# A change to a kernel

A Trainium2 kernel in Tile. Each change is traced through the code before it is run; then its result is given, and at the end why.

## The inputs

From the reference program:

~~~python
D_MODEL = 1024
BATCH = 1
SEQ = 1024
DEPTH = 1
HEAD_DIM = 64
POOL_WINDOWS = (2, 4, 8, 16)
POOL_GROUPS = 4
POOL_GROUP_DIM = D_MODEL // 16
POOL_WIDTH = POOL_GROUPS * POOL_GROUP_DIM
N_Q_HEADS = D_MODEL // 128
N_KV_HEADS = 2
Q_PER_KV = N_Q_HEADS // N_KV_HEADS
WINDOW = 128
ATTN_BLOCK = 128
ATTN_WIDTH = N_Q_HEADS * HEAD_DIM
KV_WIDTH = N_KV_HEADS * HEAD_DIM
CHUNK = 128
SGU_GROUPS = 4
SGU_GROUP_DIM = D_MODEL // 16
SGU_WIDTH = SGU_GROUPS * SGU_GROUP_DIM
N_BRANCHES = 3
IN_COLS = POOL_WIDTH + ATTN_WIDTH + 2 * KV_WIDTH + 2 * SGU_WIDTH + N_BRANCHES * D_MODEL
D_FF = 2816
CONV_WIDTH = 3
ROPE_THETA = 10000.0
EPS = 1e-6
kernel_name = "hybrid_pool_swa_sgu_convffn"
_first_inputs = setup_inputs
_narrow_inputs = setup_inputs
~~~

The reference program's inputs, by name, type and shape:

~~~text
x: float32 [1, 1024, 1024]
positions: int32 [1, 1024]
norm1: float32 [1, 1024]
w_in: float32 [1, 1024, 4608]
q_norm: float32 [1, 64]
k_norm: float32 [1, 64]
sinks: float32 [1, 8]
w_pool: float32 [1, 4, 64, 64]
pool_scale: float32 [1, 256]
sgu_v_norm: float32 [1, 64]
w_s: float32 [1, 4, 128, 128]
b_s: float32 [1, 4, 128]
w_proj_a: float32 [1, 256, 1024]
w_proj_b: float32 [1, 512, 1024]
w_proj_c: float32 [1, 256, 1024]
w_out: float32 [1, 1024, 1024]
norm2: float32 [1, 1024]
w_up: float32 [1, 1024, 5632]
conv_w: float32 [1, 3, 5632]
conv_b: float32 [1, 5632]
w_down: float32 [1, 2816, 1024]
~~~

## The kernel

This version passes the check below. Parts that the changes do not touch are left out, as marked.

~~~python
from contextlib import nullcontext
import concourse.bass as bass
import concourse.tile as tile
from concourse import mybir
F32 = mybir.dt.float32
F32R = mybir.dt.float32r
I32 = mybir.dt.int32
AF = mybir.ActivationFunctionType
ALU = mybir.AluOpType
AX = mybir.AxisListType
P = 128
S = 1024
D = 1024
T = 512
KD = D // P
NT = T // P
D_FF = 2816
NC_FF = D_FF // P
HD = 64
NQ = 8
EPS = 1e-6
NEG = -1.0e30
RT_D = 32.0
MAGIC = 12582912.0
TWO_PI_PARTS = (6.28125, 0.0019340515136718750, 1.2552365660667419e-06, 2.2851054714033646e-11)
PI_F = 3.1415925
C_ID, C_MASK, C_RC, C_FREQ, C_INVW = 0, 128, 384, 416, 448
C_N = 450
HK = KD // 2
KEPT = ("hh", "x", "sm2", "rs", "ss", "ssx", "raw", "w")
N_PRE = 7
def trunk_kernel(tc, x, positions, norm1, w_in, q_norm, k_norm, sinks, w_pool, pool_scale,
                 sgu_v_norm, w_s, b_s, w_proj_a, w_proj_b, w_proj_c, w_out, norm2,
                 w_up, conv_w, conv_b, w_down, cst_d, out, dbg=None, stop=None):
    nc = tc.nc
    act, dve, pe, pool, sp = nc.scalar, nc.vector, nc.tensor, nc.gpsimd, nc.sync
    x, out = x[0], out[0]
    w_in, w_pool, w_s, w_up, w_down = w_in[0], w_pool[0], w_s[0], w_up[0], w_down[0]
    w_proj_a, w_proj_b, w_proj_c, w_out = w_proj_a[0], w_proj_b[0], w_proj_c[0], w_out[0]
    def f(ap):
        return ap.bitcast(F32)
    def dump(name, ap):
        if dbg and name in dbg:
            sp.dma_start(dbg[name], ap)
    dp_cm = tc.tile_pool(name="spill", bufs=1, space=bass.MemoryType.DRAM)
    dp = dp_cm.__enter__()
    kp_cm = tc.tile_pool(name="keep", bufs=1)
    kp = kp_cm.__enter__()
    mp_cm = tc.tile_pool(name="main", bufs=1)
    mp = mp_cm.__enter__()
    psm_cm = tc.tile_pool(name="psm", bufs=1, space=bass.MemoryType.PSUM)
    psm = psm_cm.__enter__()
    uid = [0]
    def slot(tag, bufs, shape, dt, pl=None):
        uid[0] += 1
        return (pl or (kp if tag in KEPT else mp)).tile(shape, dt, tag=tag, name=f"{tag}_{uid[0]}", bufs=bufs)
    def mm_ps(shape=(P, T), dt=F32):
        return slot("mm", 4, list(shape), dt, psm)
    def at_ps(shape=(P, 2, T), dt=F32):
        return slot("at", 2, list(shape), dt, psm)
    def raw(shape):
        return slot("raw", 3, shape, F32)
    def sm2(n=T, dt=F32):
        return slot("sm2", 5, [P, n], dt)
    def t4(shape, dt=F32):
        return slot("t4", 8, shape, dt)
    def split(hi, lo, src):
        split.last = act.activation(hi, src, AF.Copy).ins
        dve.tensor_tensor(lo, src, f(hi), ALU.subtract)
    def split_scaled(hi, lo, src, s):
        act.activation(hi, src, AF.Copy, scale=s)
        dve.scalar_tensor_tensor(lo, src, s, f(hi), ALU.mult, ALU.subtract)
    cA = kp.tile([P, 128 + 16 + 176], F32, name="cA")
    ident = cA[:, 0:128]
    g1c, g2c = cA[:, 128:136], cA[:, 136:144]
    cvc = cA[:, 144:320]
    p1_cm = tc.tile_pool(name="ph1", bufs=1)
    p1 = p1_cm.__enter__()
    cst = p1.tile([P, C_N - 82], F32, name="cst")
    sp.dma_start(ident, cst_d[:, 0:128])
    ck = lambda a, n: cst[:, a - 128 : a - 128 + n]
    mask = ck(C_MASK, 256)
    xs = {}
    def load_x(t):
        xs[t] = [slot("x", 4, [P, D], F32) for _ in range(NT)]
        for i in range(NT):
            r = t * T + i * P
            sp.dma_start(xs[t][i], x[r : r + P, :])
    load_x(0)
    g1row = sm2(P)[0:22, :]
    for dst, src in ((0, norm1), (8, norm2), (16, pool_scale)):
        n = src.shape[1] // P
        sp.dma_start(g1row[dst : dst + n, :], src.rearrange("o (r c) -> (o r) c", c=P))
    sp.dma_start(g1row[18:22, :], b_s[0])
    cB = p1.tile([P, 6 + 8], F32, name="cB")
    pscale, bsc, posf = cB[:, 0:2], cB[:, 2:6], cB[:, 6:14]
    def newton(y, v, z):
        dve.tensor_scalar(y.bitcast(I32), v.bitcast(I32), -0.5, float(0x5F3759DF), ALU.mult, ALU.add)
        for it in range(3):
            dve.tensor_tensor(z, y, y, ALU.mult)
            dve.scalar_tensor_tensor(z, z, -0.5, v, ALU.mult, ALU.mult)
            dve.scalar_tensor_tensor(y, z, 1.5, y, ALU.add, ALU.mult)
    def rsqrt(ss, n, inv, mul=None, y=None):
        w = slot("rs", 4, [P, 3, 16], F32)
        v, y_, z = (w[:, j, 0:n] for j in range(3))
        y = y_ if y is None else y
        dve.tensor_scalar(v, ss, inv, EPS, ALU.mult, ALU.add)
        newton(y, v, z)
        if mul is not None:
            dve.tensor_scalar(y, y, mul, None, ALU.mult)
        return y
    clock = [0.0]
    tasks = []
    def tick():
        again = True
        while again:
            again = False
            for tk in list(tasks):
                if tk[0] <= clock[0] and tk in tasks:
                    step(tk)
                    again = True
    def step(tk):
        try:
            tk[0] = clock[0] + (next(tk[1]) or 0.0)
        except StopIteration:
            tasks.remove(tk)
    def spawn(gen, after=0.0):
        tk = [clock[0] + after, gen]
        tasks.append(tk)
        return tk
    def need(tk):
        while tk in tasks:
            step(tk)
    def three(ps, a, b, first, last, n=T):
        pe.matmul(ps, a(0), b(0), start=first, stop=False)
        pe.matmul(ps, a(0), b(1), start=False, stop=False)
        r = pe.matmul(ps, a(1), b(0), start=False, stop=last)
        clock[0] += 3 * n * 0.216 / 512
        return r
    def transposed(dst, k, srcs, gcol, ps):
        for i in range(NT):
            pe.transpose(ps[:, i * P : (i + 1) * P], srcs[i], ident)
        clock[0] += 0.45
        split_scaled(dst[k][:, 0, :], dst[k][:, 1, :], ps, gcol[:, k : k + 1])
    def sumsq(ss, i, j, src):
        junk = sm2()
        act.activation(junk, src, AF.Square, accum_out=ss[:, 2 * i + j : 2 * i + j + 1])
    def rstd_of(ss, i0, n):
        w = slot("rs", 4, [P, 3, 16], F32)
        v, y, z = (w[:, j, 0:n] for j in range(3))
        sv = ss.rearrange("p (i j) -> p i j", j=2)
        dve.scalar_tensor_tensor(v, sv[:, i0 : i0 + n, 0], D * EPS, sv[:, i0 : i0 + n, 1], ALU.add, ALU.add)
        newton(y, v, z)
        return y
    def norm_x(t, i):
        ss = slot("ss", 3, [P, 16], F32)[:, 0:8]
        sumsq(ss, 0, 0, xs[t][i][:, 0:T])
        if t == 0 and i == NT - 1:
            xh = xs[t][i][:, T:]
            dve.tensor_tensor_reduce(sm2(), xh, xh, 1.0, 0.0, ALU.mult, ALU.add, ss[:, 1:2])
        else:
            sumsq(ss, 0, 1, xs[t][i][:, T:])
        rs = rstd_of(ss, 0, 1)
        return dve.tensor_scalar(xs[t][i], xs[t][i], rs, RT_D, ALU.mult, ALU.mult)
    def new_h():
        return [t[:, k] for t in [slot("hh", 2, [P, HK, 2, T], F32R) for _ in range(2)] for k in range(HK)]
    for i in range(NT):
        normed = norm_x(0, i)
    pa = mm_ps()
    pe.transpose(pa[:, 0:22], g1row, ident[0:22, 0:22])
    act.activation(cA[:, 128:144], pa[:, 0:16], AF.Copy)
    act.activation(cB[:, 0:6], pa[:, 16:22], AF.Copy)
    h = new_h()
    pst = [mm_ps() for _ in range(4)]
# ... lines 175 to 178 left out
    def tok_stream(w, c0, n, nk):
        spk = T // n
        for kb in range(0, nk, 2 * spk):
            rw = raw([P, 2 * spk, n])
            last_raw[0] = sp.dma_start(rw, w[kb * P : (kb + 2 * spk) * P, c0 : c0 + n].rearrange("(k p) c -> p k c", p=P))
            for s2 in range(2):
                wt = slot("wa", 3, [P, 2, spk, n], F32R, p1)
                split(wt[:, 0], wt[:, 1], rw[:, s2 * spk : (s2 + 1) * spk, :])
                yield [(lambda e, wt=wt, q=q: wt[:, e, q, :]) for q in range(spk)]
    class Stream:
        def __init__(self, w, c0, n, nk, behind=None):
            self.gen, self.n, self.nk, self.behind = tok_stream(w, c0, n, nk), n, nk, behind
            self.nxt = None
            self.take()
        def take(self):
            got = self.nxt
            with tc.issue_after(self.behind) if self.behind else nullcontext():
                self.nxt = next(self.gen, None)
            return got
    def tok_major(src, st, evac, ahead=None):
        n, nk = st.n, st.nk
        ps = [mm_ps() for _ in range(NT)]
        k, after = 0, None
        while k < nk:
            wts = st.take()
            if st.nxt is None and ahead:
                after = Stream(*ahead)
            for wt in wts:
                for i in range(NT):
                    three(ps[i][:, 0:n], lambda e: src[k][:, e, i * P : (i + 1) * P], wt, k == 0, k == nk - 1, n)
                k += 1
                if k < nk:
                    tick()
        for i in range(NT):
            evac(i, ps[i][:, 0:n])
        return after
    def w_gran(w, c0):
        rw = raw([P, KD, P])
        sp.dma_start(rw, w[:, c0 : c0 + P].rearrange("(k p) c -> p k c", p=P))
        hi = slot("w", 4, [P, KD, P], F32R)
        lo = slot("w", 4, [P, KD, P], F32R)
        split(hi, lo, rw)
        return (hi, lo)
    def chan_major(ps, wt, src):
        nk = len(src)
        for k in range(nk):
            r = three(ps, lambda e: wt[e][:, k, :], lambda e: src[k][:, e, :], k == 0, k == nk - 1)
            if k == 3:
                tick()
        tick()
        return r
    identr = p1.tile([P, P], F32R, name="identr")
    wpool = p1.tile([P, 2, 2, P], F32R, name="wpool")
    wsT = p1.tile([P, 2, 4, P], F32R, name="wsT")
    kT = p1.tile([P, 4, 5 * P], F32R, name="kT")
    vT = p1.tile([P, 5, 2, 2, HD], F32R, name="vT")
    tabs = p1.tile([P, 2, 2 * NT, 32], F32, name="tabs")
    hist = p1.tile([P, 2, 16], F32, name="hist")
    act.activation(identr, ident, AF.Copy)
    pool.memset(f(kT[:, :, 0:P]), 0.0)
    pool.memset(hist, 0.0)
    gains = p1.tile([P, 3, HD], F32, name="gains")
    sink_t = p1.tile([P, 4 * NQ], F32, name="sink_t")[:, 0:NQ]
    def setup_rope():
        with tc.issue_after(last_raw[0].ins):
            sp.dma_start(cst[:, 0 : C_N - 128], cst_d[:, 128:])
            posi = slot("sm2", 5, [8, P], I32)
            sp.dma_start(posi, positions.rearrange("o (r c) -> (o r) c", c=P))
            for i, src in enumerate((q_norm, k_norm, sgu_v_norm)):
                sp.dma_start(gains[:, i, :], src.partition_broadcast(P).rearrange("p o c -> p (o c)"))
            sp.dma_start(sink_t, sinks.partition_broadcast(P).rearrange("p o c -> p (o c)"))
        posf8 = sm2(P)[0:8, :]
        dve.tensor_copy(posf8, posi)
        pp = at_ps()[:, 0, :]
        pe.transpose(pp[:, 0:8], posf8, ident[0:8, 0:8])
        dve.tensor_copy(posf, pp[:, 0:8])
        rope_tables()
    def setup_rest():
        rowc = sm2(2 * P)
        cw = conv_w[0].rearrange("w (r c) -> (w r) c", c=P)
        cb = conv_b[0].rearrange("(r c) -> r c", c=P)
# ... lines 260 to 286 left out
        cs, sn = (tabs[:, q].rearrange("p b f -> p (b f)") for q in range(2))
# ... lines 288 to 300 left out
    def rope(dst, src, b0, nb, n):
        tmp = t4([P, 1024])[:, 0 : nb * n * HD].rearrange("p (b g d) -> p b g d", b=nb, g=n)
        cs, sn = (tabs[:, q, b0 : b0 + nb, :].unsqueeze(2).to_broadcast([P, nb, n, 32]) for q in range(2))
        for lo in (0, 32):
            dve.tensor_tensor(tmp[:, :, :, lo : lo + 32], src[:, :, :, 32 - lo : 64 - lo], sn, ALU.mult)
            dve.tensor_tensor(dst[:, :, :, lo : lo + 32], src[:, :, :, lo : lo + 32], cs, ALU.mult)
        m = lambda a, lo: a.rearrange("p b g d -> p (b g) d")[:, :, lo : lo + 32]
        dve.tensor_tensor(m(dst, 0), m(dst, 0), m(tmp, 0), ALU.subtract)
        dve.tensor_tensor(m(dst, 32), m(dst, 32), m(tmp, 32), ALU.add)
# ... lines 310 to 363 left out
        parts = (1,) if first else (0, 1)
        st = slot("st", 2, [P, 8, NQ], F32)
# ... lines 366 to 391 left out
        def flip(s):
            pt = at_ps([P, 2, 4, P])
            for c in parts:
                for hh in range(4):
                    pe.transpose(pt[:, c, hh, :], s[:, hh, c * P : (c + 1) * P], ident)
            clock[0] += 0.9
            pair = t4([P, 2, 4, P], F32R), t4([P, 2, 4, P], F32R)
            cs = slice(parts[0], 2)
            split(pair[0][:, cs], pair[1][:, cs], pt[:, cs])
            return pair
# ... lines 402 to 425 left out
        v3 = v.rearrange("p b (g c) -> p (b g) c", c=HD)
# ... lines 427 to 437 left out
        ps = at_ps([P, 4, 256])
# ... lines 439 to 446 left out
        ps = at_ps()
# ... lines 448 to 478 left out
    def h_ahead(t, dst):
        for i in range(NT):
            norm_x(t, i)
            yield 3
    def h_flip(t, dst):
        for k2 in range(0, KD, 2):
            ps = at_ps()
            for q in range(2):
                k = k2 + q
                transposed(dst, k, [xs[t][i][:, k * P : (k + 1) * P] for i in range(NT)], g1c, ps[:, q])
            yield 4
    def norm2_flip(x2, ss, dst, gap, psf, lead):
# ... lines 491 to 493 left out
        for j in range(2):
# ... lines 495 to 500 left out
            for k2 in range(0, 4, 2):
                ps = psf()
                for q in range(2):
                    kk = k2 + q
                    k = 4 * j + kk
                    transposed(dst, k, [xn[i][:, kk * P : (kk + 1) * P] for i in range(NT)], g2c, ps[q])
                    plain = sm2()
                    act.activation(plain, ps[q], AF.Copy, scale=g2c[:, k : k + 1])
                    sp.dma_start(h2d[k // 2][:, k % 2, :], plain)
                yield gap
    def up_raw(o, c):
        rw = raw([P, KD, P])
        c0 = o * D_FF + c * P
        sp.dma_start(rw, w_up[:, c0 : c0 + P].rearrange("(k p) c -> p k c", p=P))
        return rw
    def up_split(src, wt):
        split(wt[:, 0], wt[:, 1], src)
        return wt
    def up_early(c):
        g = up_raw(0, c)
        return {n: up_split(a, slot("w", 4, [P, 2, HK, P], F32R)) for n, a in (("P1", g[:, 0:HK, :]), ("P2", g[:, HK:, :]))}
    def proj_ac(n):
        cols = slice(n * P, n * P + P)
        rw = raw([P, 4, P])
        sp.dma_start(rw[:, 0:2, :], w_proj_a[:, cols].rearrange("(k p) c -> p k c", p=P))
        sp.dma_start(rw[:, 2:4, :], w_proj_c[:, cols].rearrange("(k p) c -> p k c", p=P))
        wp = slot("wp", 2, [P, 2, 4, P], F32R)
        split(wp[:, 0], wp[:, 1], rw)
        return wp
    def proj_b(n):
        cols = slice(n * P, n * P + P)
        rw = raw([P, 4, P])
        for g in range(2):
            sp.dma_start(rw[64 * g : 64 * g + 64, :, :], w_proj_b[256 * g : 256 * g + 256, cols].rearrange("(j d) c -> d j c", d=HD))
        wp = slot("wp", 2, [P, 2, 4, P], F32R)
        split(wp[:, 0], wp[:, 1], rw)
        return wp
    def gated(th, wp, k0, src):
        ps = mm_ps()
        nk = len(src)
        for k in range(nk):
            three(ps, lambda e: wp[:, e, k0 + k, :], src[k], k == 0, k == nk - 1)
        return ps
    x2, sss = [], []
    h2d = [dp.tile([P, 2, T], F32, name=f"h2d{k}") for k in range(4)]
    gd = [dp.tile([P, S], F32, name=f"gd{c}") for c in range(NC_FF)]
    mark = [None]
    spawn(setup_rest(), 24)
    st = Stream(w_in, 768, 256, KD, normed.ins)
    for t in range(2):
        kv = t4([P, NT, 256])
        qs = [t4([P, 2, T]) for _ in range(2)]
        st = tok_major(h, st, lambda i, ps: act.activation(kv[:, i, :], ps, AF.Copy), (w_in, 256, T, KD))
        if t == 0:
            setup_rope()
        kvt = spawn(kv_prep(t, kv))
        tick()
        st = tok_major(h, st, lambda i, ps: act.activation(qs[i // 2][:, i % 2, :], ps, AF.Copy), (w_in, 1024, T, KD))
        need(kvt)
        qa = slot("qa", 1, [P, NT, 1024], F32R)
# ... lines 561 to 568 left out
        def ev(i, ps):
            if i == 0:
                with tc.issue_after(split.last):
                    act.preload_act_table(AF.Gelu_apprx_tanh)
            act.activation(v[:, i, :], ps[:, 256:512], AF.Gelu_apprx_tanh)
            act.activation(u[:, i, :], ps[:, 0:256], AF.Gelu_apprx_tanh)
# ... lines 575 to 577 left out
        side = [spawn(sgu(u, v, sg))]
        tick()
        part = slot("part", 1, [P, KD, T], F32)
        mxs = [lambda q, m=m: m[:, q, :] for m in mx]
        sgs = [lambda q, m=m: m[:, q, :] for m in sg]
        qv = qa.rearrange("p b (e j q) -> p b e j q", e=2, j=4)
        ats = [lambda q, j=j: qv[:, :, q, j, :] for j in range(4)]
        pend = []
        att = []
        merged = []
        def finish_unit():
            kind, n, th, wp = pend.pop(0)
            if kind == 0:
                if n == 0:
                    need(side[1]), need(side[2])
                ps = gated(th, wp, 0, mxs)
                dve.scalar_tensor_tensor(part[:, n, :], th, 1.0, ps, ALU.add, ALU.mult)
            elif kind == 1:
                if n == 0:
                    need(side[0])
                ps = gated(th, wp, 2, sgs)
                dve.scalar_tensor_tensor(th, th, 1.0, ps, ALU.add, ALU.mult)
                dve.tensor_tensor(part[:, n, :], part[:, n, :], th, ALU.add)
            else:
                if n == 0:
# ... lines 603 to 606 left out
                dve.scalar_tensor_tensor(th, th, 1.0, ps, ALU.add, ALU.mult)
                dve.tensor_tensor(th, th, part[:, n, :], ALU.add)
                mg = merged[n]
                act.activation(mg[:, 0, :], th, AF.Copy, scale=0.5)
                mark[0] = dve.scalar_tensor_tensor(mg[:, 1, :], th, 0.5, f(mg[:, 0, :]), ALU.mult, ALU.subtract)
        wp = None
        for i, c0 in enumerate(units):
            if i + 1 < len(units):
                wn = w_gran(w_in, units[i + 1])
            else:
# ... lines 617 to 621 left out
            if i >= 2:
                kind, n = ((i - 2) % 2, (i - 2) // 2) if i < 18 else (2, i - 18)
                if kind != 1:
                    wp = proj_b(n) if kind == 2 else proj_ac(n)
            if i == 20 and t == 0:
                load_x(1)
                spawn(h_ahead(1, None))
            if i == 2:
                for q in qt:
                    need(q)
                for b in range(NT):
                    att.append(spawn(attention(t, b, qa, rqs), 4 + 24 * b))
            ps = mm_ps()
            chan_major(ps, wt, h)
            if i < 2:
                side.append(spawn(pooling(t, i, ps, mx)))
            else:
                th = slot("th", 3, [P, T], F32)
                act.activation(th, ps, AF.Tanh, scale=0.5)
                pend.append((kind, n, th, wp))
                if len(pend) > 1:
                    finish_unit()
            wt = wn
        while pend:
            finish_unit()
        while tasks:
            step(tasks[0])
        ss = slot("ssx", 2, [P, 32], F32)[:, 0:8]
        if t == 0:
            h = new_h()
            spawn(h_flip(1, h), 0.1)
        else:
            h2a = new_h()
            spawn(norm2_flip(x2[0], sss[0], h2a, 5, lambda: [a[:, q] for a in [at_ps()] for q in range(2)], 4))
        if t == 1:
            up0 = [up_early(c) for c in range(2)]
        for nh in range(2):
            def evo(i, ps, nh=nh):
                xh = x2t[i][:, nh * T : (nh + 1) * T]
                dve.tensor_tensor(xh, xh, ps, ALU.add)
                sumsq(ss, i, nh, xh)
                if nh == 1:
                    sp.dma_start(out[(t * NT + i) * P : (t * NT + i + 1) * P, :], x2t[i])
            ahead = (w_out, T, T, KD) if nh == 0 else (w_in, 768, 256, KD) if t == 0 else None
            st = tok_major(merged, st, evo, ahead)
        while tasks:
            step(tasks[0])
        x2.append(x2t)
        sss.append(ss)
    p1_cm.__exit__(None, None, None)
    psm_cm.__exit__(None, None, None)
    mp_cm.__exit__(None, None, None)
    ff_cm = tc.tile_pool(name="ff", bufs=1, reuse_waits="tile")
    ffp = ff_cm.__enter__()
    psb_cm = tc.tile_pool(name="psb", bufs=1, space=bass.MemoryType.PSUM, reuse_waits="tile")
    psb = psb_cm.__enter__()
    def bank():
        return slot("bk", 8, [P, T], F32, psb)
    def q_(shape, dt=F32):
        return slot("q", 13, shape, dt, ffp)
    def h_(shape, dt=F32):
        return slot("hq", 5, shape, dt, ffp)
    h_b22, h_t1, h_t2, h_t3, h_t4 = (h_([P, 2, HK, T], F32R) for _ in range(5))
    def halves(t):
        return lambda e, k: t[:, e, k, :]
    rhs = {"P1": lambda e, k: h2a[k][:, e, :], "P2": lambda e, k: h2a[HK + k][:, e, :], "P3": halves(h_b22),
           "P4": halves(h_t4), "P5": halves(h_t1), "P6": halves(h_t2), "P7": halves(h_t3)}
    def h_second():
        with tc.issue_after(mark[0].ins):
            rs = rstd_of(sss[1], 0, NT)
        for i in range(NT):
            dve.tensor_scalar(x2[1][i], x2[1][i], rs[:, i : i + 1], RT_D, ALU.mult, ALU.mult)
        yield 0.1
        b12, t1 = [], []
        for j in range(2):
            for hh in range(2):
                dst, first = q_([P, 2, T]), q_([P, 2, T])
                sp.dma_start(first, h2d[2 * j + hh])
                for q in range(2):
                    kk = 4 * j + 2 * hh + q
                    ps = bank()
                    for i in range(NT):
                        pe.transpose(ps[:, i * P : (i + 1) * P], x2[1][i][:, kk * P : (kk + 1) * P], ident)
                    clock[0] += 0.45
                    act.activation(dst[:, q, :], ps, AF.Copy, scale=g2c[:, kk : kk + 1])
                yield 0.1
                two = slice(2 * hh, 2 * hh + 2)
                if j == 0:
                    b12.append(dst), t1.append(first)
                    dve.tensor_tensor(first, dst, first, ALU.add)
                    split(h_t1[:, 0, two, :], h_t1[:, 1, two, :], first)
                else:
                    t2, t4 = q_([P, 2, T]), first
                    dve.tensor_tensor(t2, t1[hh], dst, ALU.subtract)
                    split(h_t2[:, 0, two, :], h_t2[:, 1, two, :], t2)
                    dve.tensor_tensor(b12[hh], b12[hh], dst, ALU.subtract)
                    split(h_t3[:, 0, two, :], h_t3[:, 1, two, :], b12[hh])
                    dve.tensor_tensor(t4, t4, t2, ALU.subtract)
                    split(h_t4[:, 0, two, :], h_t4[:, 1, two, :], t4)
                    split(h_b22[:, 0, two, :], h_b22[:, 1, two, :], dst)
                yield 0.1
    pre_d = [dp.tile([P, 2, T], F32, name=f"pre{c}") for c in range(N_PRE)]
    held = {}
    def up_prep(c, ws, names):
        g = up_raw(0, c)
        if names == PRE:
            yield
            for n, a in (("P1", g[:, 0:HK, :]), ("P2", g[:, HK:, :])):
                ws[n] = up_split(a, slot("w", 4, [P, 2, HK, P], F32R))
                yield
            return
        v = up_raw(1, c)
        if names == REST:
            st = held.setdefault(c, {})
            st["s"], st["ug"] = sm2(), q_([P, S])
            sp.dma_start(st["s"], pre_d[c][:, 0, :])
            sp.dma_start(st["ug"][:, 0:T], pre_d[c][:, 1, :])
        a11, a12, a21, a22 = g[:, 0:HK, :], g[:, HK:, :], v[:, 0:HK, :], v[:, HK:, :]
        sa, sb = q_([P, 2, HK, P]), q_([P, 2, HK, P])
        s1, s2, s3, s4 = sa[:, 0], sa[:, 1], sb[:, 0], sb[:, 1]
        yield
        pool.tensor_tensor(s1, a21, a22, ALU.add)
        pool.tensor_tensor(s2, s1, a11, ALU.subtract)
        pool.tensor_tensor(s3, a11, a21, ALU.subtract)
        pool.tensor_tensor(s4, a12, s2, ALU.subtract)
        for n in names:
            wt = slot("w", 4, [P, 2, HK, P], F32R) if n in ("P1", "P6", "P2") else q_([P, 2, HK, P], F32R)
            ws[n] = up_split({"P1": a11, "P2": a12, "P3": s4, "P4": a22, "P5": s1, "P6": s2, "P7": s3}[n], wt)
            yield
    def conv(u, c):
        col = lambda w: cvc[:, w * 44 + c : w * 44 + c + 1]
        y = slot("x", 4, [P, S], F32)
        act.activation(y, u, AF.Identity, bias=col(3), scale=col(2))
        yield y
        for w in (1, 0):
            n = 2 - w
            dve.scalar_tensor_tensor(y[:, n:], u[:, 0 : S - n], col(w), y[:, n:], ALU.mult, ALU.add)
            yield y
    def gate(c, ug, uv):
        for yv in conv(uv, NC_FF + c):
            yield
        for yg in conv(ug, c):
            yield
        act.activation(yg, yg, AF.Silu)
        dve.tensor_tensor(yg, yg, yv, ALU.mult)
        sp.dma_start(gd[c], yg)
    after = [iter(())]
    def up(c, names, ws, prep):
        st = held.setdefault(c, {})
        for n in names:
            start = n in ("P1", "P6", "P5")
            if start:
                st[n] = bank()
            ps = st["P1" if n in ("P1", "P2") else "P6" if n in ("P6", "P7", "P4") else "P5"]
            for k in range(HK):
                pe.matmul(ps, ws[n][:, 0, k, :], rhs[n](0, k), start=start and k == 0, stop=False, skip_group_check=True)
                pe.matmul(ps, ws[n][:, 0, k, :], rhs[n](1, k), start=False, stop=False, skip_group_check=True)
                pe.matmul(ps, ws[n][:, 1, k, :], rhs[n](0, k), start=False, stop=k == HK - 1, skip_group_check=True)
                clock[0] += 0.68
            if n == "P1":
                st["s"] = sm2()
                act.activation(st["s"], ps, AF.Copy)
                if names == PRE:
                    sp.dma_start(pre_d[c][:, 0, :], st["s"])
            elif n == "P2" and names == PRE:
                c11 = sm2()
                act.activation(c11, ps, AF.Copy)
                sp.dma_start(pre_d[c][:, 1, :], c11)
            elif n == "P2":
                st["ug"] = q_([P, S])
                act.activation(st["ug"][:, 0:T], ps, AF.Copy)
            elif n == "P6":
                st["v2"] = sm2()
                dve.tensor_tensor(st["v2"], st["s"], ps, ALU.add)
            elif n == "P7":
                st["v3"] = sm2()
                dve.tensor_tensor(st["v3"], st["s"], ps, ALU.add)
            elif n == "P5":
                st["uv"] = q_([P, S])
                dve.scalar_tensor_tensor(st["uv"][:, T:], st["v3"], -1.0, ps, ALU.mult, ALU.add)
            elif n == "P4":
                dve.tensor_tensor(st["uv"][:, 0:T], st["s"], ps, ALU.add)
            else:
                dve.scalar_tensor_tensor(st["ug"][:, T:], st["v2"], -1.0, ps, ALU.mult, ALU.add)
            tick()
            next(prep, None)
            next(after[0], None)
        if names == PRE:
            held.pop(c)
        else:
            for _ in after[0]:
                pass
            after[0] = gate(c, st["ug"], st["uv"])
            held.pop(c)
    PRE = ("P1", "P2")
    FULL = ("P1", "P6", "P2", "P7", "P5", "P4", "P3")
    REST = ("P6", "P7", "P5", "P4", "P3")
    turns = [(c, PRE) for c in range(N_PRE)] + [(c, REST if c < N_PRE else FULL) for c in range(NC_FF)]
    wss = up0 + [{} for _ in turns[2:]]
    preps = [iter(()) if i < 2 else up_prep(*turns[i][:1], wss[i], turns[i][1]) for i in range(len(turns))]
    spawn(h_second(), 0.1)
    for i, (c, names) in enumerate(turns):
        nxt = preps[i + 1] if i + 1 < len(turns) else iter(())
        next(nxt, None)
        if i == N_PRE:
            while tasks:
                step(tasks[0])
        up(c, names, wss[i], nxt)
        for _ in nxt:
            pass
    A11, A21, A12, A22, B11, B12, B21, B22 = range(8)
    parts = ((0, 6), (6, 11))
    ORDERS = (("P1", "P6", "P2", "P7", "P4", "P3", "P5"), ("P1", "P6", "P2", "P7", "P4", "P5", "P3"))
    raws, sums, ops = {}, {}, {}
    def two(r, a, b):
        return r[:, a : b + 1 : b - a, :]
    def load(q, which):
        e, o = 2 * q, 2 * q + 1
        for x in which:
            if x < B11:
                src = gd[e if x < A12 else o][:, (x % 2) * T : (x % 2) * T + T]
            else:
                f0 = (e if x < B21 else o) * P
                src = w_down[f0 : f0 + P, (x % 2) * T : (x % 2) * T + T]
            sp.dma_start(raws[q][:, x, :], src)
    def fetch(a, b):
        for j, q in enumerate(range(a, b)):
            raws[q] = slot("hh", 2, [P, 8, T], F32) if j in (0, 2) else h_([P, 8, T])
            sums[q] = {}
            load(q, (A11, B11))
        for q in range(a, b):
            load(q, (A21, A22, B12, B22))
        for q in range(a, b):
            load(q, (A12, B21))
    def operands(p, r, st):
        if p == "P1":
            src = two(r, A11, B11)
        elif p == "P6":
            st["1"], st["2"] = q_([P, 2, T]), q_([P, 2, T])
            dve.tensor_tensor(st["1"], two(r, A21, B12), two(r, A22, B11), ALU.add)
            dve.tensor_tensor(st["2"], st["1"], two(r, A11, B22), ALU.subtract)
            src = st["2"]
        elif p == "P2":
            src = two(r, A12, B21)
        elif p == "P7":
            src = q_([P, 2, T])
            dve.tensor_tensor(src, two(r, A11, B12), two(r, A21, B22), ALU.subtract)
        elif p == "P5":
            src = st["1"]
        else:
            j, a = (1, B21) if p == "P4" else (0, A12)
            d4 = q_([P, T])
            dve.tensor_tensor(d4, r[:, a, :], st["2"][:, j, :], ALU.subtract)
            src = (r[:, A22, :], d4) if p == "P4" else (d4, r[:, B22, :])
        hi, lo = slot("w", 4, [P, 2, T], F32R), slot("x", 4, [P, 2, T], F32R)
        if isinstance(src, tuple):
            for j in range(2):
                split(hi[:, j, :], lo[:, j, :], src[j])
        else:
            split(hi, lo, src)
        return hi, lo
    state = {}
    def put(i, dh, fill):
        o = raw([P, T])
        fill(o)
        pool.dma_start(out[i * P : (i + 1) * P, dh * T : (dh + 1) * T], o, accum_op=ALU.add)
    def evacuate(part, p, i, ps):
        if p == "P1" and i == 0:
            state["sv"] = h_([P, 8, T])
            state["v3"] = [sm2() for _ in range(NT)]
        s, v2, v3 = state["sv"][:, i, :], state["sv"][:, NT + i, :], state["v3"][i]
        c22 = lambda o: dve.scalar_tensor_tensor(o, v3, -1.0, ps, ALU.mult, ALU.add)
        c12 = lambda o: dve.scalar_tensor_tensor(o, v2, -1.0, ps, ALU.mult, ALU.add)
        last = p == ORDERS[part][-1]
        if p == "P1":
            act.activation(s, ps, AF.Copy)
        elif p == "P2":
            put(i, 0, lambda o: act.activation(o, ps, AF.Copy))
        elif p in ("P6", "P7"):
            dve.tensor_tensor(v2 if p == "P6" else v3, s, ps, ALU.add)
        elif p == "P4":
            put(NT + i, 0, lambda o: dve.tensor_tensor(o, s, ps, ALU.add))
        elif p == "P3" and not last:
            dve.tensor_tensor(v3, v3, ps, ALU.add)
        else:
            if last:
                put(i, 1, c12)
            if p == "P5":
                put(NT + i, 1, c22)
    todo = [(part, p, q) for part, (a, b) in enumerate(parts) for p in ORDERS[part] for q in range(a, b)]
    ahead = 3
    fetch(*parts[0])
    for _ in after[0]:
        pass
    for j in range(ahead):
        _, p, q = todo[j]
        ops[todo[j]] = operands(p, raws[q], sums[q])
    sets = {}
    for j, (part, p, q) in enumerate(todo):
        a, b = parts[part]
        start = q == a and p in ("P1", "P6", ORDERS[part][-2])
        if start:
            sets[p] = [bank() for _ in range(NT)]
        ps = sets["P1" if p in ("P1", "P2") else "P6" if p in ("P6", "P7", "P4") else ORDERS[part][-2]]
        if j + ahead < len(todo):
            pn, n, qn = todo[j + ahead]
            ops[todo[j + ahead]] = operands(n, raws[qn], sums[qn])
        hi, lo = ops.pop((part, p, q))
        for i in range(NT):
            ts = slice(i * P, (i + 1) * P)
            pe.matmul(ps[i], hi[:, 0, ts], hi[:, 1, :], start=start, stop=False, skip_group_check=True)
            pe.matmul(ps[i], hi[:, 0, ts], lo[:, 1, :], start=False, stop=False, skip_group_check=True)
            pe.matmul(ps[i], lo[:, 0, ts], hi[:, 1, :], start=False, stop=q == b - 1, skip_group_check=True)
            if q == b - 1:
                evacuate(part, p, i, ps[i])
        if p == "P3" and q == a and part + 1 < len(parts):
            fetch(*parts[part + 1])
    ff_cm.__exit__(None, None, None)
    kp_cm.__exit__(None, None, None)
    psb_cm.__exit__(None, None, None)
    dp_cm.__exit__(None, None, None)
_INS = ['x', 'positions', 'norm1', 'w_in', 'q_norm', 'k_norm', 'sinks', 'w_pool', 'pool_scale',
        'sgu_v_norm', 'w_s', 'b_s', 'w_proj_a', 'w_proj_b', 'w_proj_c', 'w_out', 'norm2',
        'w_up', 'conv_w', 'conv_b', 'w_down']
_OUTS = [((1, S, D), 'float32')]
def _constants():
    import numpy as np
    c = np.zeros((P, C_N), np.float32)
    c[:, C_ID : C_ID + P] = np.eye(P, dtype=np.float32)
    i, j = np.arange(P)[:, None], np.arange(P)[None, :]
    c[:, C_MASK : C_MASK + P] = np.where(j > i, 0.0, NEG)
    c[:, C_MASK + P : C_MASK + 2 * P] = np.where(j <= i, 0.0, NEG)
    t = np.arange(16)
    for jt in range(2):
        for half in range(2):
# ... lines 957 to 962 left out
def kernel(**inputs):
    import numpy as _np
    import concourse.bacc as _bacc
    from concourse.bass_utils import run_bass_kernel_spmd as _run
    nc = _bacc.Bacc("TRN2", target_bir_lowering=False, num_devices=1, dynamic_dma_scratch_size=1024)
    arrays, args = {}, []
    ins = {n: _np.ascontiguousarray(inputs[n]) for n in _INS}
    ins["cst"] = _constants()
    for name, a in ins.items():
        arrays[f"in_{name}_dram"] = a
        args.append(nc.dram_tensor(f"in_{name}_dram", a.shape, mybir.dt.from_np(a.dtype), kind="ExternalInput").ap())
    for i, (shape, dtype) in enumerate(_OUTS):
        dt = mybir.dt.from_np(_np.dtype(dtype))
        args.append(nc.dram_tensor(f"out_{i}_dram", shape, dt, kind="ExternalOutput").ap())
    with tile.TileContext(nc, schedule_with_timeline_sim=True) as tc:
        trunk_kernel(tc, *args)
    r = _run(nc, [arrays], core_ids=[0])
    return r.results[0]["out_0_dram"]
~~~

## The check

Each version is built for the chip and then run in the instruction-level simulator with its race detector on. The run must end, and the outputs must be finite and agree with the reference within bounds. A version can fail by a data race, a semaphore race, a deadlock, NaN or inf, wrong values, a read of memory that it has not written, or a refusal by the build. The simulator fills memory that was never written with NaN and refuses most reads of bytes that still belong to an earlier tile. Tile gives a tile its slot at its first write; tiles of one tag take their slots in the order in which the code first writes them, while other ready work may be reordered; a deadlock over slots is found when the kernel is built.

## Change 1, to the kernel above

~~~diff
--- before.py
+++ after.py
@@ -29,6 +29,8 @@
 HK = KD // 2
 KEPT = ("hh", "x", "sm2", "rs", "ss", "ssx", "raw", "w")
 N_PRE = 7
+PRE_SETS = ((0, 1), (2, 3), (4, 5, 6))
+LOADS, READY = 9, 7
 def trunk_kernel(tc, x, positions, norm1, w_in, q_norm, k_norm, sinks, w_pool, pool_scale,
                  sgu_v_norm, w_s, b_s, w_proj_a, w_proj_b, w_proj_c, w_out, norm2,
                  w_up, conv_w, conv_b, w_down, cst_d, out, dbg=None, stop=None):
@@ -722,7 +724,8 @@
                 yield 0.1
     pre_d = [dp.tile([P, 2, T], F32, name=f"pre{c}") for c in range(N_PRE)]
     held = {}
-    def up_prep(c, ws, names):
+    def up_prep(c, names):
+        ws = wss[c, names]
         g = up_raw(0, c)
         if names == PRE:
             yield
@@ -765,73 +768,94 @@
         act.activation(yg, yg, AF.Silu)
         dve.tensor_tensor(yg, yg, yv, ALU.mult)
         sp.dma_start(gd[c], yg)
-    after = [iter(())]
-    def up(c, names, ws, prep):
-        st = held.setdefault(c, {})
-        for n in names:
-            start = n in ("P1", "P6", "P5")
-            if start:
-                st[n] = bank()
-            ps = st["P1" if n in ("P1", "P2") else "P6" if n in ("P6", "P7", "P4") else "P5"]
-            for k in range(HK):
-                pe.matmul(ps, ws[n][:, 0, k, :], rhs[n](0, k), start=start and k == 0, stop=False, skip_group_check=True)
-                pe.matmul(ps, ws[n][:, 0, k, :], rhs[n](1, k), start=False, stop=False, skip_group_check=True)
-                pe.matmul(ps, ws[n][:, 1, k, :], rhs[n](0, k), start=False, stop=k == HK - 1, skip_group_check=True)
-                clock[0] += 0.68
-            if n == "P1":
-                st["s"] = sm2()
-                act.activation(st["s"], ps, AF.Copy)
-                if names == PRE:
-                    sp.dma_start(pre_d[c][:, 0, :], st["s"])
-            elif n == "P2" and names == PRE:
-                c11 = sm2()
-                act.activation(c11, ps, AF.Copy)
-                sp.dma_start(pre_d[c][:, 1, :], c11)
-            elif n == "P2":
-                st["ug"] = q_([P, S])
-                act.activation(st["ug"][:, 0:T], ps, AF.Copy)
-            elif n == "P6":
-                st["v2"] = sm2()
-                dve.tensor_tensor(st["v2"], st["s"], ps, ALU.add)
-            elif n == "P7":
-                st["v3"] = sm2()
-                dve.tensor_tensor(st["v3"], st["s"], ps, ALU.add)
-            elif n == "P5":
-                st["uv"] = q_([P, S])
-                dve.scalar_tensor_tensor(st["uv"][:, T:], st["v3"], -1.0, ps, ALU.mult, ALU.add)
-            elif n == "P4":
-                dve.tensor_tensor(st["uv"][:, 0:T], st["s"], ps, ALU.add)
-            else:
-                dve.scalar_tensor_tensor(st["ug"][:, T:], st["v2"], -1.0, ps, ALU.mult, ALU.add)
-            tick()
-            next(prep, None)
-            next(after[0], None)
-        if names == PRE:
+    gates = []
+    def up(c, names, n):
+        st, ws = held.setdefault(c, {}), wss[c, names]
+        start = n in ("P1", "P6", "P5")
+        if start:
+            st[n] = bank()
+        ps = st["P1" if n in ("P1", "P2") else "P6" if n in ("P6", "P7", "P4") else "P5"]
+        for k in range(HK):
+            pe.matmul(ps, ws[n][:, 0, k, :], rhs[n](0, k), start=start and k == 0, stop=False, skip_group_check=True)
+            pe.matmul(ps, ws[n][:, 0, k, :], rhs[n](1, k), start=False, stop=False, skip_group_check=True)
+            pe.matmul(ps, ws[n][:, 1, k, :], rhs[n](0, k), start=False, stop=k == HK - 1, skip_group_check=True)
+            clock[0] += 0.68
+        if n == "P1":
+            st["s"] = sm2()
+            act.activation(st["s"], ps, AF.Copy)
+            if names == PRE:
+                sp.dma_start(pre_d[c][:, 0, :], st["s"])
+        elif n == "P2" and names == PRE:
+            c11 = sm2()
+            act.activation(c11, ps, AF.Copy)
+            sp.dma_start(pre_d[c][:, 1, :], c11)
+        elif n == "P2":
+            st["ug"] = q_([P, S])
+            act.activation(st["ug"][:, 0:T], ps, AF.Copy)
+        elif n == "P6":
+            st["v2"] = sm2()
+            dve.tensor_tensor(st["v2"], st["s"], ps, ALU.add)
+        elif n == "P7":
+            st["v3"] = sm2()
+            dve.tensor_tensor(st["v3"], st["s"], ps, ALU.add)
+            if names == REST:
+                c22(st, st["P5"])
+        elif n == "P5":
+            if names == FULL:
+                c22(st, ps)
+        elif n == "P4":
+            dve.tensor_tensor(st["uv"][:, 0:T], st["s"], ps, ALU.add)
+        else:
+            dve.scalar_tensor_tensor(st["ug"][:, T:], st["v2"], -1.0, ps, ALU.mult, ALU.add)
+        tick()
+        if gates and next(gates[0], 0) == 0:
+            gates.pop(0)
+        if n == names[-1]:
             held.pop(c)
-        else:
-            for _ in after[0]:
-                pass
-            after[0] = gate(c, st["ug"], st["uv"])
-            held.pop(c)
+            if names != PRE:
+                gates.append(gate(c, st["ug"], st["uv"]))
+    def c22(st, ps):
+        st["uv"] = q_([P, S])
+        dve.scalar_tensor_tensor(st["uv"][:, T:], st["v3"], -1.0, ps, ALU.mult, ALU.add)
     PRE = ("P1", "P2")
     FULL = ("P1", "P6", "P2", "P7", "P5", "P4", "P3")
-    REST = ("P6", "P7", "P5", "P4", "P3")
-    turns = [(c, PRE) for c in range(N_PRE)] + [(c, REST if c < N_PRE else FULL) for c in range(NC_FF)]
-    wss = up0 + [{} for _ in turns[2:]]
-    preps = [iter(()) if i < 2 else up_prep(*turns[i][:1], wss[i], turns[i][1]) for i in range(len(turns))]
+    REST = ("P6", "P5", "P7", "P4", "P3")
+    turns = [(c, n, PRE) for cs in PRE_SETS for n in PRE for c in cs]
+    full, rest = list(range(N_PRE, NC_FF)), list(range(N_PRE))
+    while full:
+        late = [(rest[0], n, REST) for n in REST] if rest and len(full) <= 2 * len(rest) - 1 else []
+        line = [(full[0], n, FULL) for n in FULL]
+        if late:
+            rest.pop(0)
+        turns += late[:3] + line[:1] + late[3:] + line[1:]
+        full.pop(0)
+    wss = {(c, names): {} for c, _, names in turns}
+    for c, ws in enumerate(up0):
+        wss[c, PRE] = ws
+    preps = {key: iter(()) if wss[key] else up_prep(*key) for key in wss}
+    begun = set()
+    def begin(j):
+        c, _, names = turns[min(j, len(turns) - 1)]
+        if (c, names) not in begun:
+            begun.add((c, names))
+            next(preps[c, names], None)
     spawn(h_second(), 0.1)
-    for i, (c, names) in enumerate(turns):
-        nxt = preps[i + 1] if i + 1 < len(turns) else iter(())
-        next(nxt, None)
-        if i == N_PRE:
+    filled = 0
+    for j, (c, n, names) in enumerate(turns):
+        if n == FULL[0] and names == FULL and tasks:
             while tasks:
                 step(tasks[0])
-        up(c, names, wss[i], nxt)
-        for _ in nxt:
-            pass
+        begin(j + LOADS)
+        while filled < min(j + READY, len(turns)):
+            cc, nn, names2 = turns[filled]
+            begin(filled)
+            while nn not in wss[cc, names2]:
+                next(preps[cc, names2])
+            filled += 1
+        up(c, names, n)
     A11, A21, A12, A22, B11, B12, B21, B22 = range(8)
     parts = ((0, 6), (6, 11))
-    ORDERS = (("P1", "P6", "P2", "P7", "P4", "P3", "P5"), ("P1", "P6", "P2", "P7", "P4", "P5", "P3"))
+    ORDERS = (("P1", "P2", "P6", "P7", "P4", "P3", "P5"), ("P1", "P2", "P6", "P7", "P4", "P5", "P3"))
     raws, sums, ops = {}, {}, {}
     def two(r, a, b):
         return r[:, a : b + 1 : b - a, :]
@@ -848,71 +872,80 @@
         for j, q in enumerate(range(a, b)):
             raws[q] = slot("hh", 2, [P, 8, T], F32) if j in (0, 2) else h_([P, 8, T])
             sums[q] = {}
-            load(q, (A11, B11))
+            load(q, (A11, B11, A12, B21))
         for q in range(a, b):
-            load(q, (A21, A22, B12, B22))
-        for q in range(a, b):
-            load(q, (A12, B21))
+            load(q, (A21, B12, A22, B22))
+    def presum(r, st):
+        st["1"], st["2"] = q_([P, 2, T]), q_([P, 2, T])
+        dve.tensor_tensor(st["1"], two(r, A21, B12), two(r, A22, B11), ALU.add)
+        dve.tensor_tensor(st["2"], st["1"], two(r, A11, B22), ALU.subtract)
     def operands(p, r, st):
         if p == "P1":
             src = two(r, A11, B11)
         elif p == "P6":
-            st["1"], st["2"] = q_([P, 2, T]), q_([P, 2, T])
-            dve.tensor_tensor(st["1"], two(r, A21, B12), two(r, A22, B11), ALU.add)
-            dve.tensor_tensor(st["2"], st["1"], two(r, A11, B22), ALU.subtract)
             src = st["2"]
         elif p == "P2":
             src = two(r, A12, B21)
         elif p == "P7":
-            src = q_([P, 2, T])
-            dve.tensor_tensor(src, two(r, A11, B12), two(r, A21, B22), ALU.subtract)
+            src = two(r, A11, B12)
+            dve.tensor_tensor(src, src, two(r, A21, B22), ALU.subtract)
         elif p == "P5":
             src = st["1"]
+        elif p == "P4":
+            d4 = two(r, A12, B21)
+            dve.tensor_tensor(d4, d4, st["2"], ALU.subtract)
+            src = two(r, A22, B21)
         else:
-            j, a = (1, B21) if p == "P4" else (0, A12)
-            d4 = q_([P, T])
-            dve.tensor_tensor(d4, r[:, a, :], st["2"][:, j, :], ALU.subtract)
-            src = (r[:, A22, :], d4) if p == "P4" else (d4, r[:, B22, :])
+            src = two(r, A12, B22)
         hi, lo = slot("w", 4, [P, 2, T], F32R), slot("x", 4, [P, 2, T], F32R)
-        if isinstance(src, tuple):
-            for j in range(2):
-                split(hi[:, j, :], lo[:, j, :], src[j])
-        else:
-            split(hi, lo, src)
+        split(hi, lo, src)
         return hi, lo
     state = {}
-    def put(i, dh, fill):
-        o = raw([P, T])
-        fill(o)
+    def add(i, dh, o):
         pool.dma_start(out[i * P : (i + 1) * P, dh * T : (dh + 1) * T], o, accum_op=ALU.add)
     def evacuate(part, p, i, ps):
         if p == "P1" and i == 0:
             state["sv"] = h_([P, 8, T])
             state["v3"] = [sm2() for _ in range(NT)]
         s, v2, v3 = state["sv"][:, i, :], state["sv"][:, NT + i, :], state["v3"][i]
-        c22 = lambda o: dve.scalar_tensor_tensor(o, v3, -1.0, ps, ALU.mult, ALU.add)
-        c12 = lambda o: dve.scalar_tensor_tensor(o, v2, -1.0, ps, ALU.mult, ALU.add)
-        last = p == ORDERS[part][-1]
+        over = lambda v: dve.scalar_tensor_tensor(v, v, -1.0, ps, ALU.mult, ALU.add)
         if p == "P1":
             act.activation(s, ps, AF.Copy)
         elif p == "P2":
-            put(i, 0, lambda o: act.activation(o, ps, AF.Copy))
+            o = raw([P, T])
+            act.activation(o, ps, AF.Copy)
+            add(i, 0, o)
         elif p in ("P6", "P7"):
             dve.tensor_tensor(v2 if p == "P6" else v3, s, ps, ALU.add)
         elif p == "P4":
-            put(NT + i, 0, lambda o: dve.tensor_tensor(o, s, ps, ALU.add))
-        elif p == "P3" and not last:
-            dve.tensor_tensor(v3, v3, ps, ALU.add)
+            dve.tensor_tensor(s, s, ps, ALU.add)
+            add(NT + i, 0, s)
+        elif part + 1 < len(parts):
+            if p == "P3":
+                dve.tensor_tensor(v3, v3, ps, ALU.add)
+            else:
+                for ti, v in ((i, v2), (NT + i, v3)):
+                    over(v)
+                    add(ti, 1, v)
+        elif p == "P5":
+            over(v3)
+            add(NT + i, 1, v3)
+            o = state["o"][:, i, :]
+            dve.tensor_tensor(o, o, v2, ALU.subtract)
         else:
-            if last:
-                put(i, 1, c12)
-            if p == "P5":
-                put(NT + i, 1, c22)
+            o = state["o"][:, i, :]
+            dve.tensor_tensor(o, o, ps, ALU.add)
+            sp.dma_start(out[i * P : (i + 1) * P, T:], o)
+    def olds():
+        state["o"] = h_([P, NT, T])
+        for i in range(NT):
+            sp.dma_start(state["o"][:, i, :], out[i * P : (i + 1) * P, T:])
     todo = [(part, p, q) for part, (a, b) in enumerate(parts) for p in ORDERS[part] for q in range(a, b)]
     ahead = 3
     fetch(*parts[0])
-    for _ in after[0]:
-        pass
+    for g in gates:
+        for _ in g:
+            pass
     for j in range(ahead):
         _, p, q = todo[j]
         ops[todo[j]] = operands(p, raws[q], sums[q])
@@ -923,6 +956,10 @@
         if start:
             sets[p] = [bank() for _ in range(NT)]
         ps = sets["P1" if p in ("P1", "P2") else "P6" if p in ("P6", "P7", "P4") else ORDERS[part][-2]]
+        if p == "P2":
+            presum(raws[q], sums[q])
+        if p == "P4" and q == a and part + 1 == len(parts):
+            olds()
         if j + ahead < len(todo):
             pn, n, qn = todo[j + ahead]
             ops[todo[j + ahead]] = operands(n, raws[qn], sums[qn])
~~~

### Trace

1. The diff, in order.
- Constants `PRE_SETS`, `LOADS`, `READY` are added.
- `up_prep` takes its dictionary from `wss[c, names]`.
- `up` becomes one product per call. The single `after[0]` generator becomes the list `gates`. REST runs P5 before P7, and `c22` writes `uv` (tag q).
- `turns` becomes a list of single products, with REST channels woven among FULL ones. `begin` and `filled` drive loads and splits (tags raw, q, w, sm2).
- `ORDERS` puts P2 second, and `fetch` loads A12 and B21 in its first pass.
- `presum` is split off. P7 and P4 operands overwrite parts of `raws`.
- `evacuate` works in place, and `olds` adds an h_ tile.
- All `gates` are drained after `fetch(*parts[0])`. `presum` and `olds` are called in the down loop.

2. Keys and preparation. `wss` gets (0, PRE) and (1, PRE) from `up0`, so both have empty generators; every other key gets `up_prep`. Before `up`, the loop `while nn not in wss[cc, names2]` runs the generator until that weight exists, so `ws[n]` is there at each use. At the last turn `min` clamps both indices. This closes.

3. REST product order. P6 gives v2 = s + ps. P5 opens its own bank. P7 adds to the P6 bank, writes v3, then calls `c22(st, st["P5"])`, which reads the P5 bank before P3 accumulates there. P4 writes `uv[:, 0:T]` after `c22` has created `uv`. P3 ends with `ug`. For FULL, P7 precedes P5, so v3 exists. The values match the old formulas.

4. Weaving. `full` starts as 7..21 and `rest` as 0..6. The test is len(full) <= 2*len(rest) - 1. With 15 and 14 left it fails against 13; with 13 left (channel 9) rest 0 joins. Then rest 1 joins with 11, 2 with 13, 3 with 15, 4 with 17, 5 with 19 and 6 with 21. The last group is therefore 6-P6, 6-P5, 6-P7, 21-P1, 6-P4, 6-P3, then 21-P6, P2, P7, P5, P4, P3. Channel 6 ends only six turns before the end.

5. How fast are gates consumed? `gate` yields three times in the `uv` conv loop and three times in the `ug` one; the seventh `next` runs Silu, the multiply and `sp.dma_start(gd[c], yg)`, then returns 0 and pops. So one gate costs 7 calls. Each `up` call makes one `next`, before any append. Yielded values are None, not 0, so nothing pops early.

6. Backlog in calls, first trips. Channel 7 ends: 7. Channel 8 uses 7 and adds 7: 7. Group 9: six calls leave 1, gate 0 makes 8, six calls leave 2, gate 9 makes 9. Channel 10: 9. Each woven group has 12 calls for 14 units of gate work, so it adds 2; a plain channel adds none.

7. Middle and last trips. After group 11 the backlog is 11, after 13 it is 13, after 15 it is 15, after 17 it is 17, after 19 it is 19. Channel 20 leaves 19: 5 of gate 5, 7 of gate 19, 7 of gate 20. In the last group the six calls up to 6-P3 finish gate 5 and take one of gate 19, leaving 13; gate 6 is appended, 20. The six calls of channel 21 finish gate 19, leaving 14: gates 20 and 6, both untouched. Gate 21 is appended. At the end `gates` is [gate 20, gate 6, gate 21], none begun.

8. Does anything read `gd[6]` before gate 6 runs? The code says `fetch(*parts[0])` and only then `for g in gates: for _ in g: pass`. `parts[0]` is (0, 6). For q = 3, `load(q, (A11, B11, A12, B21))` has e = 6, o = 7; A11 gives `src = gd[6][:, 0:512]`, and the second pass's A21 gives `gd[6][:, 512:1024]`. Both DMAs are traced before the only write, `sp.dma_start(gd[6], yg)`. Tile orders by traced accesses, so it sees a read and then a write: the write may wait for the read, but the read has no writer to wait for. In the old code only gate 21 was open here, and `gd[21]` belongs to q = 10 in part 1, fetched later. The new backlog removes that margin. `gd[6]` is a DRAM pool tile with no earlier write, so this is a read of unwritten memory on every schedule.

9. Gates 20 and 21 write `gd[20]` and `gd[21]`, both q = 10, fetched in part 1 after the drain. Those two close. Gates 0 to 5 were finished before fetch, and so were 7 to 11.

10. Could a slot cycle stop the build first? Tag raw has 3 slots. Group start s: rest begins at s-9, its partner at s-6, and the partner's v needs the rest's g, released by the pool sums, which need only sa and sb. The next full channel begins at s+3, when `filled` was already s+9, past all rest splits. Tag sm2: s of the rest, s, v2, v3 of the channel before, then v2 of the rest make 5; the earlier ones are released by products that need none of the later tiles. Tag q: the delayed gates hold `uv` and `ug`, but a gate needs only x slots and those two tiles, so it is ready work. No cycle appears, though a full q total is not formed here.

11. Down phase. `two` gives A22,B21 = 3,6; A12,B22 = 2,7; A12,B21 = 2,6; A11,B12 = 0,5; A21,B22 = 1,7. `presum` for part 0 runs at j = 6..11, and P6 operands at j = 9..14, three turns later for each q. P7 overwrites A11 and B12 after presum and P1 have read them. P4 overwrites A12 and B21 after P2 has read them, and P3 then takes the reduced A12. This closes.

12. h_ slots: part 0 has four raws plus `sv`, 5 of 5. Part 1 has three raws, `sv` and `o`, 5 of 5. q in part 0: 12 presum tiles of 13. `over` and the in-place adds are SBUF with one PSUM input, legal for VectorE: the Trainium skill, "PSUM — Partial Sum Buffer", allows at most one PSUM tensor input.

13. Weighing. The certain fault is the load of `gd[6]` in `fetch(0, 6)` before gate 6 is even traced. A slot cycle is only a remote possibility, and NaN downstream would be a consequence of the same read. The forecast is a read of memory never written.

Verdict before the run: it reads memory that it has not written, or goes out of bounds (chance of passing: 4 in 100).

### Result

The version produced NaN or inf.

~~~text
NonfiniteError: gd6_240 has 65536 nan elements, 100%
~~~

## Trying a fix

Step 8 found this fault. `gd6_240` is `gd[6]`. Its 65536 NaN elements are 128 x 512, all of the half `gd[6][:, 0:512]` that `fetch(*parts[0])` loads as A11 for q = 3, before the drain traces gate 6. The drain has to precede that fetch.

~~~diff
--- before.py
+++ after.py
@@ -943,8 +943,8 @@
     todo = [(part, p, q) for part, (a, b) in enumerate(parts) for p in ORDERS[part] for q in range(a, b)]
     ahead = 3
-    fetch(*parts[0])
     for g in gates:
         for _ in g:
             pass
+    fetch(*parts[0])
     for j in range(ahead):
         _, p, q = todo[j]
~~~

With the drain first, gates 20, 6 and 21 store their `gd` tiles before any load of them is traced, so Tile gives the reads a writer. The gates first-write only x slots and `fetch` only hh and hq slots, so no tag changes its order, and no gate waits for a fetched tile. What remains is a second fault hidden in the down phase: its in-place operands or the late `olds` tile. Recounted, those close, so a pass is likely. Chance of passing: 88 in 100.

The patched version passed the check.

The pass confirms that the drain ahead of `fetch(*parts[0])` removes the unwritten read, and that the down phase behind it holds in the simulator; the patched version was not run on a chip. It cures the fault. "has to precede" is too wide: only gate 6 must, so gates 20 and 21 lose their place behind the loads. The 65536 elements fit the A21 half as well as `gd[6][:, 0:512]`.

## Why change 1 failed

The deciding rule is Tile's: it orders accesses as they are traced, so a read traced before its write gets no wait on that write. The NaN fill is the checker's. A chip would be harmed too, since the DMA would load whatever DRAM held.

The passing kernel drained `after[0]` before replacing it, so only gate 21 stayed open at the fetch. `gd[21]` is not read until part 1.

The trace in hindsight. The forecast was right about the fault, though the check reported it as NaN. Step 8 decided it, with step 7 supplying the list [gate 20, gate 6, gate 21]. The recount gives the same backlog: 7, 9, 11, 13, 15, 17, 19, and 21 at the end with gate 21. The unwritten read shows as NaN in the DRAM tile itself, before any value computed from it. The doubt of step 10 about a slot cycle, left with "a full q total is not formed here", is settled: the run got as far as NaN, so a program was built. The first result did not test step 11; the patched version ran through the down phase and passed, which agrees with it.

To carry over. When one pending generator becomes a queue with a fixed number of steps per turn, count work added against steps given, list what is still open at the end, and check that each consumer's loads are traced after the writes those generators hold.
